# A change to a kernel

A Trainium2 kernel in raw Bass for eight cores. Each change is traced through the code before it is run; then its result is given, and at the end why.

## The inputs

From the reference program:

~~~python
D_MODEL = 1024
BATCH = 8
SEQ = 4096
DEPTH = 2
DEC_BATCH = 8
DEC_SEQ = 32
PAST_LEN = 4096
CHUNK = 64
N_EVEN = (DEPTH + 1) // 2
N_ODD = DEPTH // 2
POOL_GROUPS = 4
POOL_WINDOWS = (2, 4, 8, 16)
POOL_WIDTH = D_MODEL // 2
POOL_GROUP_DIM = POOL_WIDTH // POOL_GROUPS
POOL_HIST = max(POOL_WINDOWS) - 1
ATT_WIDTH = D_MODEL // 2
ATT_HEADS = 8
ATT_HEAD_DIM = ATT_WIDTH // ATT_HEADS
LEFT_CHUNKS = 8
BAND = LEFT_CHUNKS * CHUNK
REL_CLIP = 128
ML_WIDTH = D_MODEL
ML_HEADS = 4
ML_HEAD_DIM = ML_WIDTH // ML_HEADS
EVEN_IN = 2 * POOL_WIDTH + 4 * ATT_WIDTH
ODD_IN = 5 * ML_WIDTH + 2 * ML_HEADS
RMS_EPS = 1e-6
LN_EPS = 1e-6
def setup_inputs(seed: int = 0) -> dict:
    key = jax.random.key(seed)
    ks = jax.random.split(key, 20)
    nrm = jax.random.normal
    f32 = jnp.float32
    cache_rows = min(BAND, PAST_LEN)
    b_i = 0.1 * nrm(ks[16], (N_ODD, ML_HEADS), f32)
    b_f = jnp.linspace(3.0, 6.0, ML_HEADS, dtype=f32)[None, :] + 0.1 * nrm(ks[17], (N_ODD, ML_HEADS), f32)
    return {
        "x_prompt": nrm(ks[0], (BATCH, SEQ, D_MODEL), f32),
        "x_sample": nrm(ks[1], (DEC_BATCH, DEC_SEQ, D_MODEL), f32),
        "cache_pool": nrm(ks[2], (N_EVEN, DEC_BATCH, POOL_HIST, POOL_WIDTH), f32),
        "cache_k": nrm(ks[3], (N_EVEN, DEC_BATCH, cache_rows, ATT_HEADS, ATT_HEAD_DIM), f32),
        "cache_v": nrm(ks[4], (N_EVEN, DEC_BATCH, cache_rows, ATT_HEADS, ATT_HEAD_DIM), f32),
        "state_C": 0.05 * nrm(ks[5], (N_ODD, DEC_BATCH, ML_HEADS, ML_HEAD_DIM, ML_HEAD_DIM), f32),
        "state_n": 0.5 * jnp.abs(nrm(ks[6], (N_ODD, DEC_BATCH, ML_HEADS, ML_HEAD_DIM), f32)),
        "state_m": nrm(ks[7], (N_ODD, DEC_BATCH, ML_HEADS), f32),
        "norm_pre": 1.0 + 0.05 * nrm(ks[8], (DEPTH, D_MODEL), f32),
        "norm_post": 1.0 + 0.05 * nrm(ks[9], (DEPTH, D_MODEL), f32),
        "w_in_even": nrm(ks[10], (N_EVEN, D_MODEL, EVEN_IN), f32) * D_MODEL ** -0.5,
        "w_pool_mix": nrm(ks[11], (N_EVEN, POOL_GROUPS, POOL_GROUP_DIM, POOL_GROUP_DIM), f32) * POOL_GROUP_DIM ** -0.5,
        "pool_scale": 1.0 + 0.1 * nrm(ks[12], (N_EVEN, POOL_WIDTH), f32),
        "rel_bias": 0.5 * nrm(ks[13], (N_EVEN, ATT_HEADS, 2 * REL_CLIP + 1), f32),
        "w_out_even": nrm(ks[14], (N_EVEN, POOL_WIDTH + ATT_WIDTH, D_MODEL), f32) * (POOL_WIDTH + ATT_WIDTH) ** -0.5,
        "w_in_odd": nrm(ks[15], (N_ODD, D_MODEL, ODD_IN), f32) * D_MODEL ** -0.5,
        "b_gate_odd": jnp.concatenate([b_i, b_f], axis=-1),
        "mlstm_norm": 1.0 + 0.05 * nrm(ks[18], (N_ODD, ML_WIDTH), f32),
        "w_out_odd": nrm(ks[19], (N_ODD, ML_WIDTH, D_MODEL), f32) * ML_WIDTH ** -0.5,
    }
~~~

## The kernel

This version passes the check below. Parts that the changes do not touch are left out, as marked.

~~~python
import numpy as np
from contextlib import ExitStack
import concourse.bass as bass
import concourse.mybir as mybir
from concourse.bass_utils import run_bass_kernel_spmd
F32 = mybir.dt.float32
BF16 = mybir.dt.bfloat16
ALU = mybir.AluOpType
AF = mybir.ActivationFunctionType
AX = mybir.AxisListType
D = 1024
T = 4096
NS = 32
NMT = 8
NCH = 32
POOLW = (2, 4, 8, 16)
EPS = 1e-6
class Sig:
    def __init__(self, nc, stack, name, marks, by=1):
        self.name = name
        self.sem = stack.enter_context(nc.semaphore("s_" + name))
        self.marks = marks
        self.by = by
        self.n = 0
        self.layer = 0
# ... lines 26 to 30 left out
    def tick(self, *key):
        self.n += self.by
        self.marks[self.flat(key)] = self.n
        return self.sem, self.by
    def at(self, *key):
        if "second" not in self.marks:
            return self.sem, 1
        return self.sem, self.marks[self.flat(key)]
    def now(self):
        return self.sem, self.n
# ... lines 41 to 44 left out
    def wait_ge(self, sem, value):
        if self.met.get(sem.name, 0) < value:
            self.met[sem.name] = value
            self.e.wait_ge(sem, value)
class Banks:
    def __init__(self, marks, ring, layer=0):
        self.marks = marks
        self.layer = layer
        self.size = ring
        self.area = {}
        self.before = {}
        self.held = {}
        self.n = 0
    def fill(self, key, *areas):
        self.before[key] = [self.held[a] for a in areas if a in self.held]
        for a in areas:
            self.held[a] = key
        self.area[key] = areas
    def ring(self, key):
# ... lines 64 to 76 stand in the diff
    "a_sq", "a_h", "a_bank", "a_tanh", "a_exp", "a_e4", "a_post", "a_kT", "a_m", "a_C", "a_hc", "a_ctr",
    "v_const", "v_e4", "v_hT", "v_V", "v_gate", "v_pool", "v_mix", "v_PT", "v_nrm", "v_att", "v_y",
    "v_m", "v_wv", "v_S", "v_st", "v_C", "v_out", "v_oT", "v_sg",
# ... lines 80 to 86 stand in the diff
W0_COL = {"u": 0, "q": 512, "k": 1024, "V": 1536, "gp": 2048, "ga": 2560}
GROUPS = (((0, 0, 4),), ((-1, 0, 4),), ((-2, 0, 3), (3, 3, 4)), ((-3, 0, 2), (2, 2, 4)), ((-4, 0, 1), (1, 1, 4)))
# ... lines 89 to 93 left out
def l0_order(banks):
    order = []
# ... lines 96 to 98 left out
    def after(n, *s):
        later.append([n, s])
# ... lines 101 to 106 left out
    def dense(item):
        kind = item[0]
        if kind == "call":
            order.extend(s for s in item[1:] if s[0] != "ld" or s[1] < 4 * NMT)
            return
        banks.ring(item)
        order.append(item)
# ... lines 114 to 121 stand in the diff
        return {"hT": 0.45, "mix": 0.25, "call": 0.0, "pool_p": 0.2}.get(item[0], 1.73)
    def in_proj(m):
        items = []
        for j in range(4):
            items.append(("V", m, j))
# ... lines 127 to 154 stand in the diff
                items.append(("out", g, 1))
# ... lines 156 to 164 stand in the diff
        step("sq", g)
        step("h", g)
        step("ld", g + 2)
    for g in (2, 3):
        step("sq", g)
    pending = []
    for r in range(-1, NMT):
        items = round_items(r)
        groups = groups_of(r) if r >= 0 else []
# ... lines 174 to 195 stand in the diff
        dense(item)
    while later:
        passed()
    sample_order(banks, order)
    return order
def pv(banks, order, m, hp, j):
    if j == 0:
        banks.fill(("nd", m, hp), "nd")
    order.append(("pv", m, hp, j))
    if j == 4:
        order.append(("norm", m, hp))
def sample_order(banks, order):
# ... lines 208 to 210 left out
    for blk in range(4):
        banks.ring(("kTc", blk))
        order.append(("kTc", blk))
    banks.ring(("s_cpool",))
    order.append(("s_cpool",))
    for kind in ("u", "q", "k", "gp", "ga"):
# ... lines 217 to 222 stand in the diff
    banks.ring(("s_mix",))
    order.append(("s_mix",))
    for hp in range(4):
        banks.fill(("S", "s", hp, 0), "S")
        banks.fill(("nd", "s", hp), "nd")
        order.append(("s_att", hp))
# ... lines 229 to 235 stand in the diff
def rows_of(c):
    return NS if c == "s" else 128
# ... lines 238 to 241 left out
def l1_order(banks):
    order = []
# ... lines 244 to 250 left out
    def after(n, s):
        later.append([n, s])
    def put(s):
        kind = s[0]
        if kind in ("hT", "kT", "outT", "ctr", "cin"):
            banks.ring(s)
        elif kind in ("q", "gate", "k", "v", "o", "z", "out") and s not in banks.area:
            lead(s)
        elif kind in ("S", "gT"):
# ... lines 260 to 265 left out
        if kind in ("q", "gate", "k", "v", "o", "z", "out"):
# ... lines 267 to 287 left out
    def dense(c):
        r = tile_of(c)
        new = tile_chunks(r)[0] == c
        items = [("gate", r)] if new else []
        items += [("k", c, 0), ("k", c, 1), ("o", c, 0), ("z", c, 0), ("o", c, 1), ("z", c, 1), ("v", c, 0), ("v", c, 1)]
        if new:
            items += [("q", r, fc) for fc in range(8)]
        return items
# ... lines 296 to 376 left out
def build_nc(marks):
    nc = bass.Bass("TRN2", target_bir_lowering=False)
    def din(name, shape):
        return nc.dram_tensor(name, shape, F32, kind="ExternalInput").ap()
    def dout(name, shape):
        return nc.dram_tensor(name, shape, F32, kind="ExternalOutput").ap()
# ... lines 383 to 390 left out
    gpre = din("gpre", [128, 2, 8])
    gpost = din("gpost", [128, 2, D])
# ... lines 393 to 395 left out
    pscale = din("pscale", [128, 4])
# ... lines 397 to 399 left out
    corr = din("corr", [128, 4, 16])
    ident = din("ident", [128, 128])
# ... lines 402 to 420 left out
    x1d = nc.dram_tensor("x1d", [T, D], F32, kind="Internal").ap()
    x1sd = nc.dram_tensor("x1sd", [NS, D], F32, kind="Internal").ap()
    with ExitStack() as st:
        S = {n: Sig(nc, st, n, marks) for n in SIGNALS}
# ... lines 425 to 432 left out
        with ExitStack() as st0:
            def sb0(name, shape, dt=F32):
                return st0.enter_context(nc.sbuf_tensor(name, shape, dt))
# ... lines 436 to 438 left out
            E4 = sb0("E4", [128, 8, 4, 128], BF16)
            kR = sb0("kR", [128, 4, 12, 128], BF16)
            Vr = sb0("Vr", [128, 12, 512], BF16)
            qT = sb0("qT", [128, 2, 4, 512], BF16)
            xr = sb0("xr", [128, 2, D])
            h = sb0("h", [128, 2, D], BF16)
# ... lines 445 to 451 stand in the diff
            mixedT = sb0("mixedT", [128, 9, 512], BF16)
            ex = sb0("ex", [128, 3, 2, 512], BF16)
            tg = sb0("tg", [128, 2, 512])
            rr = sb0("rr", [128, 512])
            ysb = sb0("ysb", [128, D])
            xq = sb0("xq", [128, 2, D])
            junk = sb0("junk", [128, D], BF16)
            identf = sb0("identf", [128, 128])
            identb = sb0("identb", [128, 128], BF16)
            gpre_t = sb0("gpre_t", [128, 2, 8])
            gpost_t = sb0("gpost_t", [128, D])
            wmixb = sb0("wmixb", [128, 4, 128], BF16)
            pscale_t = sb0("pscale_t", [128, 4])
            corr_t = sb0("corr_t", [128, 4, 16])
            twos = sb0("twos", [128, 64], BF16)
            nhalf = sb0("nhalf", [128, 1])
            nb = sb0("nb", [128, 8, 2])
# ... lines 469 to 471 left out
            prs = sb0("prs", [128, 2, 2])
            ostg = tA[:, :, 0:512]
            biasf = xq[:].rearrange("p a (h d q) -> p (a h) d q", d=2, q=128)
            maskf = ysb[:, 0:256].rearrange("p (d q) -> p d q", d=2)
            hTs = tg[:, 0, 0:128].bitcast(BF16).rearrange("p (k t) -> p k t", k=8)
            uTs = tg[:, 0, 128:320].rearrange("p (g t) -> p g t", g=4)
            qTs = tg[:, 0, 320:384].bitcast(BF16).rearrange("p (g t) -> p g t", g=4)
            kTs = tg[:, 0, 384:448].bitcast(BF16).rearrange("p (g t) -> p g t", g=4)
            tgs = tg[:, 1, 0:256].rearrange("p (k g t) -> p k g t", k=2, g=4)
# ... lines 481 to 488 left out
            B = Banks(marks, 4)
            order = l0_order(B)
            gs_all = [(m, hp, j) for m in range(NMT) for hp, j in groups_of(m)]
            ex_slot = {k: n % 3 for n, k in enumerate(gs_all)}
            ex_prev = {k: gs_all[n - 3] if n >= 3 else None for n, k in enumerate(gs_all)}
            def bank(key):
# ... lines 495 to 500 stand in the diff
                q = Seq(e)
                def need_free(key):
                    for sv in B.free(key, S):
                        q.wait_ge(*sv)
                def transposes(key, src, n, nt, done):
# ... lines 506 to 509 left out
                    i.then_inc(*S[done].tick(key))
# ... lines 511 to 529 left out
                for s in order:
# ... lines 531 to 587 left out
                    elif kind == "out" and s[1] != "s":
                        g, hf = s[1:]
# ... lines 590 to 654 left out
            def act0(e):
                q = Seq(e)
                def from_bank(key, out, src):
                    q.wait_ge(*S["pe_bank"].at(key))
                    e.copy(out=out, in_=src).then_inc(*S["a_bank"].tick(key))
# ... lines 660 to 675 stand in the diff
                        q.wait_ge(*S["a_sq"].now())
                        q.wait_ge(*S["a_post"].now())
                        e.activation(out=junk[:], in_=xr[:, g % 2, :], func=AF.Square, scale=1.0 / 32.0, accum_out=ms[:, g:g + 1]).then_inc(*S["a_sq"].tick(g))
                    elif kind == "h":
                        g = s[1]
                        q.wait_ge(*S["g_rs"].at(g))
                        if g >= 2:
                            q.wait_ge(*S["pe_hT"].at("hT", g - 2))
                        e.activation(out=h[:, g % 2, :], in_=xr[:, g % 2, :], func=AF.Copy, scale=rs[:, g:g + 1]).then_inc(*S["a_h"].tick(g))
# ... lines 685 to 742 left out
                    elif kind == "kTc":
                        q.wait_ge(*S["pe_hT"].at(s))
                        src = bank(s).bitcast(BF16).rearrange("p (k t) -> p k t", k=8)[:, 0:4, :]
# ... lines 746 to 749 left out
                    elif kind == "s_feat":
                        src = bank(s)[:, 0:4 * NS].rearrange("p (c t) -> p c t", c=4)
# ... lines 752 to 764 left out
                    elif kind == "s_att":
# ... lines 766 to 770 left out
                        e.activation(out=ex[0:NS, hp % 2, :, 4 * NS:5 * NS], in_=pS[0:NS, :, 4 * NS:5 * NS], func=AF.Exp,
                                     scale=0.125).then_inc(*S["a_exp"].tick("s", hp))
# ... lines 773 to 778 left out
            def tanh_before(s, n):
                return tanhs[tanh_at[s] - n] if tanh_at[s] >= n else None
# ... lines 781 to 787 stand in the diff
                        q.wait_ge(*S["pe_bank"].at("mix", NMT - 1, 3))
                    elif m:
                        q.wait_ge(*S["pe_bank"].at("mix", m - 1, 3))
                    if m == NMT - 1:
                        q.wait_ge(*S["d_o0"].at("v", 3))
                        q.wait_ge(*S["d_o1"].at("k", 3))
# ... lines 794 to 821 stand in the diff
                    q.wait_ge(*S["v_nrm"].now())
                    e.tensor_tensor(out=r, in0=r, in1=gate, op=ALU.mult).then_inc(*S["v_nrm"].tick("rg", m, hp))
                    q.wait_ge(*S["v_nrm"].now())
                    if m == "s" and hp == 0:
                        q.wait_ge(*S["pe_out"].at("out", 4 * NMT - 1, 1))
                    elif m != "s" and m:
# ... lines 828 to 853 stand in the diff
                    if s[0] == "gp":
                        if m:
# ... lines 856 to 864 stand in the diff
                def hT_out(key, out, nt, *ev):
                    q.wait_ge(*S["pe_hT"].at(key))
                    src = bank(key).bitcast(BF16).rearrange("p (k t) -> p k t", k=8)[:, :, 0:nt]
                    e.tensor_tensor(out=out, in0=src, in1=gpre_t[:, 0, :].unsqueeze(2).to_broadcast([128, 8, nt]), op=ALU.mult).then_inc(*S["v_hT"].tick(*ev))
                    B.emptied(key, S["v_hT"], *ev)
# ... lines 870 to 877 stand in the diff
                        q.wait_ge(*S["v_e4"].now())
                    if kind == "hT":
                        g = s[1]
                        hT_out(s, hT[:, :, (g % 4) * 128:(g % 4 + 1) * 128], 128, g)
                    elif kind == "V":
# ... lines 883 to 886 left out
                        e.tensor_copy(out=Vr[:, (4 * m + j) % 12, :], in_=bank(s)).then_inc(*S["v_V"].tick(s))
                        if m < NMT - 1:
# ... lines 889 to 896 stand in the diff
                        q.wait_ge(*S["pe_bank"].at(key))
                        q.wait_ge(*S["v_gate"].at("gp", m, 3))
                        if m:
                            q.wait_ge(*S["pe_out"].at("out", 4 * m - 1, 1))
                        e.scalar_tensor_tensor(out=mixedT[:, g, :], in0=bank(key), scalar=pscale_t[:, g:g + 1], in1=gpT[:, g, :], op0=ALU.mult,
                                               op1=ALU.mult).then_inc(*S["v_mix"].tick(m, g))
                        B.emptied(key, S["v_mix"], m, g)
                    elif kind == "qk":
# ... lines 905 to 911 left out
                        else:
                            i0, i1, d0 = TABLED[j]
                            lo = max(i0, parts(m, j)[0][1])
                            x = ex[:, b, :, lo * 128:i1 * 128].rearrange("p h (i t) -> p h i t", t=128)
                            t = E4[:, h0:h0 + 2, d0 + lo - i0:d0 + i1 - i0, :]
                        e.tensor_tensor(out=x, in0=x, in1=t, op=ALU.mult).then_inc(*S["v_PT"].tick(s[1:]))
# ... lines 918 to 932 stand in the diff
                        q.wait_ge(*S["pe_bank"].at(s))
# ... lines 934 to 940 stand in the diff
                        q.wait_ge(*S["pe_out"].at("out", 4 * NMT - 1, 1))
                        for g in range(4):
                            i = e.scalar_tensor_tensor(out=mixedT[:, g, 0:NS], in0=bank(s)[:, g * NS:(g + 1) * NS], scalar=pscale_t[:, g:g + 1],
                                                       in1=gpT[:, g, 0:NS], op0=ALU.mult, op1=ALU.mult)
                        i.then_inc(*S["v_mix"].tick("s"))
                        B.emptied(s, S["v_mix"], "s")
                    elif kind == "s_att":
# ... lines 948 to 950 left out
                        q.wait_ge(*S["a_e4"].at("s", 1))
# ... lines 952 to 958 left out
            def pool0(e):
                q = Seq(e)
                def sums(m, ut, n):
# ... lines 962 to 964 left out
                    for g in (2, 3):
                        w = POOLW[g]
                        last = ut[:, g, :]
                        base, lo, k, i = 16 - (w - 1), -(w - 1), 1, 0
# ... lines 969 to 972 left out
                        while k < w:
                            lo = lo + k
                            cnt = n - lo
                            hi = base + k
# ... lines 977 to 979 left out
                            last, base, k, i = tB[:, i % 2, :], 0, 2 * k, i + 1
                def rstd(g, nt, col):
                    q.wait_ge(*S["a_sq"].at(g))
                    e.tensor_scalar(out=ms[0:nt, col:col + 1], in0=ms[0:nt, col:col + 1], scalar1=EPS, scalar2=None, op0=ALU.add).then_inc(*S["g_rs"].tick("eps", g))
                    q.wait_ge(*S["g_rs"].now())
                    e.tensor_tensor(out=rs[0:nt, col:col + 1], in0=ms[0:nt, col:col + 1], in1=nhalf[0:nt, :], op=ALU.pow).then_inc(*S["g_rs"].tick(g))
                def post(g, nt, par):
                    q.wait_ge(*S["a_post"].at("out", g, 1))
                    q.wait_ge(*S["g_prs"].now())
                    e.tensor_tensor(out=prs[0:nt, par, 0:1], in0=pms[0:nt, par, 0:1], in1=pms[0:nt, par, 1:2], op=ALU.add).then_inc(*S["g_prs"].tick("sum", g))
                    q.wait_ge(*S["g_prs"].now())
# ... lines 991 to 998 stand in the diff
                e.memset(nhalf[:], -0.5).then_inc(*S["g_set"].tick("nhalf"))
                for kind in ("V", "k", "u", "q", "gp", "ga"):
                    co = W0_COL[kind]
                    e.dma_start(out=W0[:, :, co:co + 512], in_=w0in[:, :, co:co + 512]).then_inc(*S["d_w" + kind].tick(0))
                    if kind == "V":
                        e.memset(uT[:, :, 0:16], 0.0).then_inc(*S["g_set"].tick("uT"))
                        e.memset(twos[:], 2.0).then_inc(*S["g_set"].tick("twos"))
                e.dma_start(out=W0[:, :, 3072:4096], in_=w0out).then_inc(*S["d_wout"].tick(0))
                e.dma_start(out=wmixb[:], in_=wmix).then_inc(*S["d_wmix"].tick(0))
                for s in order:
                    if s[0] == "sq":
                        rstd(s[1], 128, s[1])
                    elif s[0] == "pool":
                        sums(s[1], uT, 512)
                    elif s[0] == "hist":
                        m = s[1]
# ... lines 1015 to 1025 stand in the diff
                        q.wait_ge(*S["pe_pv"].at(NMT - 2, 3, 4))
                        e.dma_start(out=Vr[:, 8:12, :], in_=cv.rearrange("(b p) f -> p b f", p=128)).then_inc(*S["d_cv"].tick(0))
# ... lines 1028 to 1036 stand in the diff
                started = False
                for s in order:
                    kind = s[0]
                    if kind == "ld":
                        g = s[1]
                        if g >= 2:
                            q.wait_ge(*S["a_h"].at(g - 2))
# ... lines 1044 to 1053 stand in the diff
                            e.dma_start(out=biasf[:, 4 * p:4 * p + 4, :, :], in_=biasT[:, 4 * p:4 * p + 4, 0:2, :]).then_inc(*S["d_bias"].tick(p))
                    elif kind == "V" and s[1] == NMT - 1:
                        j = s[2]
                        q.wait_ge(*S["a_bank"].at(s))
                        e.dma_start(out=o_v_p[j * 128:(j + 1) * 128, :], in_=ostg[:, 0, :]).then_inc(*S["d_o0"].tick("v", j))
                    elif kind == "kt":
                        j = s[2]
                        q.wait_ge(*S["a_bank"].at(s))
                        e.dma_start(out=o_k_p[j * 128:(j + 1) * 128, :], in_=ostg[:, 1, :]).then_inc(*S["d_o1"].tick("k", j))
                    elif kind == "pool_p":
                        q.wait_ge(*S["a_bank"].at(s))
                        e.dma_start(out=o_pool_p, in_=ostg[0:15, 0, :]).then_inc(*S["d_o0"].tick("pool_p"))
                    elif kind == "xq":
                        g = s[1]
                        if g >= 2:
                            q.wait_ge(*S["d_y%d" % (g % 2)].at(g - 2))
# ... lines 1070 to 1076 stand in the diff
                    elif kind == "s_x":
                        e.dma_start(out=xr[0:NS, 0, :], in_=xs).then_inc(*S["d_x0"].tick("s"))
                        q.wait_ge(*S["d_y0"].at(4 * NMT - 2))
                        q.wait_ge(*S["d_y1"].at(4 * NMT - 1))
                        e.dma_start(out=biasS_sb, in_=biasS.rearrange("p h d q -> p (h d q)")).then_inc(*S["d_bias"].tick("s"))
                        q.wait_ge(*S["d_o0"].at("pool_p"))
                        e.dma_start(out=ostg[0:15, 0, :], in_=cpool).then_inc(*S["d_o0"].tick("cpool"))
                    elif kind == "s_tok":
                        which = s[1]
                        q.wait_ge(*S["a_bank"].at(s))
                        if which == "ut":
                            e.dma_start(out=o_pool_s, in_=ostg[17:32, 0, :]).then_inc(*S["d_o0"].tick("pool_s"))
                        elif which == "kt":
# ... lines 1090 to 1096 stand in the diff
            with nc.Block() as block:
                block.tensor(pe0)
# ... lines 1099 to 1103 left out
        with ExitStack() as st1:
# ... lines 1105 to 1110 left out
            xr = sb1("xr1", [128, 2, D])
            h = sb1("h1", [128, 2, D], BF16)
            hT = sb1("hT1", [128, 8, 512], BF16)
# ... lines 1114 to 1126 left out
            xq = sb1("xq1", [128, 2, D])
            ysb = sb1("ysb1", [128, D])
            junk = sb1("junk1", [128, D], BF16)
            gpost_t = sb1("gpost1_t", [128, D])
            identf = sb1("identf1", [128, 128])
            identb = sb1("identb1", [128, 128], BF16)
            tri_t = sb1("tri_t", [128, 128])
            gpre_t = sb1("gpre1_t", [128, 2, 8])
# ... lines 1135 to 1149 left out
            prs = sb1("prs1", [128, 2, 2])
# ... lines 1151 to 1178 left out
            def par(r):
                return 1 if r == "s" else r % 2
            def pe1(e):
# ... lines 1182 to 1218 left out
                for s in order1:
# ... lines 1220 to 1257 left out
                    elif kind == "ro":
# ... lines 1259 to 1268 left out
                        for b in range(2):
                            hh = 2 * p + b
# ... lines 1271 to 1309 left out
            def act1(e):
# ... lines 1311 to 1315 left out
                for s in order1:
# ... lines 1317 to 1338 left out
                    elif kind == "k":
                        c, hf = s[1:]
# ... lines 1341 to 1352 left out
                    elif kind in ("o", "z"):
                        c, hf = s[1:]
# ... lines 1355 to 1430 left out
                e.tensor_copy(out=identb[:], in_=identf[:]).then_inc(*S["v_const"].tick("identb1"))
                q.wait_ge(*S["d_c1"].at("consts"))
                e.tensor_scalar(out=bgc[0:4, :], in0=bgc[0:4, :], scalar1=-1.0, scalar2=None, op0=ALU.mult).then_inc(*S["v_const"].tick("nbf"))
                e.tensor_scalar(out=gml_t[:], in0=gml_t[:], scalar1=0.25, scalar2=None, op0=ALU.mult).then_inc(*S["v_const"].tick("gml"))
# ... lines 1435 to 1647 left out
                        e.tensor_tensor(out=a, in0=pms[0:nt, sl2(c), 0:1], in1=pms[0:nt, sl2(c), 1:2], op=ALU.add).then_inc(*S["g_prs"].tick("sum1", c))
                        q.wait_ge(*S["g_prs"].now())
                        e.tensor_scalar(out=a, in0=a, scalar1=EPS, scalar2=None, op0=ALU.add).then_inc(*S["g_prs"].tick("eps1", c))
                        q.wait_ge(*S["g_prs"].now())
                        e.tensor_tensor(out=b, in0=a, in1=nhalf[0:nt, :], op=ALU.pow).then_inc(*S["g_prs"].tick("l1", c))
# ... lines 1653 to 1655 left out
                        e.tensor_tensor(out=x, in0=ysb[0:nt, :], in1=x, op=ALU.add).then_inc(*S["g_res"].tick("l1", c))
# ... lines 1657 to 1735 left out
    corr = np.ones((128, 4, 16), np.float32)
# ... lines 1737 to 1748 left out
        marks = {}
# ... lines 1750 to 1753 left out
    biasT, mask5, biasS, corr = _host_consts(f(rel_bias))
# ... lines 1755 to 1782 left out
    pool_p = gather("pool_p", (15, 512))[None]
# ... lines 1784 to 1789 left out
~~~

## The check

Each version is built for the chip and then run in the instruction-level simulator with its race detector on. The run must end, and the outputs must be finite and agree with the reference within bounds. A version can fail by a data race, a semaphore race, a deadlock, NaN or inf, wrong values, a read of memory that it has not written, or a refusal by the build. The simulator fills memory that was never written with NaN and refuses most reads of bytes that still belong to an earlier tile.

## Change 1, to the kernel above

~~~diff
--- before.py
+++ after.py
@@ -64,13 +64,12 @@
         self.fill(key, self.n % self.size)
         self.n += 1
     def emptied(self, key, sig, *event):
-        self.marks[("emptied", self.layer, key)] = (sig.name,) + event
+        self.marks.setdefault(("emptied", self.layer, key), {})[sig.name] = event
     def free(self, key, sigs):
         out = []
         for k in self.before[key]:
-            ev = self.marks.get(("emptied", self.layer, k))
-            if ev is not None:
-                out.append(sigs[ev[0]].at(*ev[1:]))
+            for name, event in self.marks.get(("emptied", self.layer, k), {}).items():
+                out.append(sigs[name].at(*event))
         return out
 SIGNALS = (
     "pe_hT", "pe_bank", "pe_S", "pe_pv", "pe_out", "pe_kT", "pe_ro", "pe_upd", "pe_outT",
@@ -80,7 +79,7 @@
     "g_set", "g_rs", "g_sum", "g_u", "g_res", "g_prs", "g_ln", "g_zero",
 )
 LOADS = (
-    "d_const", "d_x0", "d_x1", "d_xq0", "d_xq1", "d_y0", "d_y1", "d_o0", "d_o1", "d_bias", "d_mask", "d_small", "d_wmix",
+    "d_ident", "d_gpre", "d_const", "d_x0", "d_x1", "d_xq0", "d_xq1", "d_y0", "d_y1", "d_o0", "d_o1", "d_bias", "d_mask", "d_small", "d_wmix",
     "d_wV", "d_wk", "d_wu", "d_wq", "d_wgp", "d_wga", "d_wout", "d_ck", "d_cv", "d_x1s",
     "d_c1", "d_x10", "d_x11", "d_ctr0", "d_ctr1", "d_n", "d_w1g", "d_w1k", "d_w1o", "d_w1z", "d_w1v", "d_w1q", "d_w1out",
 )
@@ -114,8 +113,10 @@
         passed()
         if kind in ("gp", "ga"):
             after(1, "gate", *item)
-        elif kind == "out" and item[2] == 1:
-            after(1, "post", item[1])
+        elif kind == "out":
+            after(1, "y", *item[1:])
+            if item[2] == 1:
+                after(1, "rms", item[1])
         elif kind == "mix":
             after(1, "mixed", item[1], item[2])
     def cost(item):
@@ -127,28 +128,38 @@
             if m == NMT - 1:
                 items.append(("kt", m, j))
         for kind in ("k", "u", "q", "gp", "ga"):
-            for c in range(3 if kind == "ga" else 4):
+            for c in range(4):
                 items.append((kind, m, c))
             if kind == "u":
                 items.append(("call", ("pool", m)))
-                items.append(("pool_p", m, 0) if m == NMT - 1 else ("call", ("hist", m)))
         if m + 1 < NMT:
             g = 4 * (m + 1)
             for at, what in ((4, (("sq", g),)), (6, (("sq", g + 1),)), (9, (("h", g), ("ld", g + 2))), (12, (("h", g + 1), ("ld", g + 3))),
                              (17, (("sq", g + 2),)), (20, (("sq", g + 3),))):
                 items.insert(at, ("call",) + what)
         return items
+    def spread_pool(m, items):
+        at = items.index(("call", ("pool", m))) + 1
+        for g in range(4):
+            at += 1
+            items.insert(at, ("call", ("pooled", m, g)) + ((("hist", m),) if g == 3 and m < NMT - 1 else ()))
+            at += 1
+        if m == NMT - 1:
+            items.insert(at, ("pool_p", m, 0))
     def round_items(r):
         items = []
-        if 0 <= r < NMT:
-            items.append(("ga", r, 3))
-        for j in range(4):
-            if r + 1 < NMT:
-                g = 4 * (r + 1) + j
-                items.append(("hT", g))
-                if j < 2:
-                    items.append(("call", ("h", g + 2), ("ld", g + 4)))
-            if r >= 1:
+        new = in_proj(r + 1) if r + 1 < NMT else []
+        if new:
+            spread_pool(r + 1, new)
+        g0 = 4 * (r + 1)
+        if new:
+            n = 4 if r + 1 == NMT - 1 else 2
+            first, new = new[:n], new[n:]
+            items.extend([("hT", g0), ("call", ("h", g0 + 2), ("ld", g0 + 4)), ("hT", g0 + 1), ("call", ("h", g0 + 3), ("ld", g0 + 5))])
+            items.extend(first)
+            items.extend([("hT", g0 + 2), ("hT", g0 + 3)])
+        if r >= 1:
+            for j in range(4):
                 g = 4 * (r - 1) + j
                 items.append(("call", ("xq", g)))
                 items.append(("out", g, 0))
@@ -156,9 +167,7 @@
         if 0 <= r < NMT:
             for g in range(4):
                 items.append(("mix", r, g))
-        if r + 1 < NMT:
-            items.extend(in_proj(r + 1))
-        return items
+        return items + new
     for g in (0, 1):
         step("ld", g)
     for g in (0, 1):
@@ -174,22 +183,26 @@
         total = sum(cost(i) for i in items)
         done = 0.0
         spread = len(groups) if r + 1 < NMT else 8
+        def take():
+            item = items.pop(0)
+            while item[0] == "out" and pending and pending[0][0] < r:
+                pv(banks, order, *pending.pop(0))
+            dense(item)
+            return cost(item)
         for n, (hp, j) in enumerate(groups):
             banks.fill(("S", r, hp, j), "S")
             step("qk", r, hp, j)
-            if n == 0:
-                done += cost(items[0])
-                dense(items.pop(0))
-                if pending:
+            if n < 2:
+                done += take()
+                if len(pending) == 2:
                     pv(banks, order, *pending.pop(0))
             while items and done < total * (n + 1) / spread - 0.2:
-                done += cost(items[0])
-                dense(items.pop(0))
-            if pending:
+                done += take()
+            if len(pending) == 2:
                 pv(banks, order, *pending.pop(0))
             pending.append((r, hp, j))
         while items:
-            dense(items.pop(0))
+            take()
     while pending:
         pv(banks, order, *pending.pop(0))
     for item in round_items(NMT):
@@ -217,6 +230,8 @@
         banks.ring(("s_feat", kind))
         order.append(("s_feat", kind))
     order.append(("s_pool",))
+    for g in range(4):
+        order.append(("s_pooled", g))
     for kind in ("ut", "kt", "V"):
         banks.ring(("s_tok", kind))
         order.append(("s_tok", kind))
@@ -229,7 +244,8 @@
     for hf in range(2):
         banks.ring(("out", "s", hf))
         order.append(("out", "s", hf))
-    order.append(("post", "s"))
+        order.append(("y", "s", hf))
+    order.append(("rms", "s"))
 CHUNKS = ["s"] + list(range(NCH))
 def tile_of(c):
     return "s" if c == "s" else c // 4
@@ -445,7 +461,7 @@
             hT = sb0("hT", [128, 8, 512], BF16)
             uT = sb0("uT", [128, 4, 528])
             gpT = sb0("gpT", [128, 4, 512], BF16)
-            gaT = sb0("gaT", [128, 4, 512], BF16)
+            gaT = sb0("gaT", [128, 5, 512], BF16)
             pooledT = sb0("pooledT", [128, 4, 512], BF16)
             tA = sb0("tA", [128, 2, 528])
             tB = sb0("tB", [128, 2, 528])
@@ -495,6 +511,8 @@
                 return pD[:, B.area[key][0], :]
             def att_chunk(m, hp):
                 return 4 + hp if hp or m % 2 == 0 else 8
+            def gate_chunk(m, c):
+                return 4 if c == 3 and m % 2 else c
             def w_of(kind):
                 return S["d_w" + {"kt": "k", "ut": "u"}.get(kind, kind)].at(0)
             def pe0(e):
@@ -660,16 +678,22 @@
                     B.emptied(key, S["a_bank"], *key)
                 def square_out(key, nt, par):
                     q.wait_ge(*S["pe_out"].at(key))
+                    before = key[1] - 2 if key[1] != "s" else 4 * NMT - 2
+                    if before >= 0:
+                        q.wait_ge(*S["g_prs"].at("sum", before))
                     q.wait_ge(*S["a_sq"].now())
                     q.wait_ge(*S["a_post"].now())
                     e.activation(out=junk[0:nt, 0:512], in_=bank(key)[0:nt, :], func=AF.Square, scale=1.0 / 32.0,
                                  accum_out=pms[0:nt, par, key[2]:key[2] + 1]).then_inc(*S["a_post"].tick(key))
-                q.wait_ge(*S["v_e4"].at("nb"))
-                for hh in range(8):
-                    q.wait_ge(*S["d_bias"].at(1))
-                    e.activation(out=E4[:, hh, 1:3, :], in_=biasf[:, hh, :, :], func=AF.Exp, bias=nb[:, hh, 0:1], scale=1.0).then_inc(*S["a_e4"].tick(hh))
+                e4_done = False
                 for s in order:
                     kind = s[0]
+                    if kind == "gp" and not e4_done:
+                        e4_done = True
+                        q.wait_ge(*S["v_e4"].at("nb"))
+                        q.wait_ge(*S["d_bias"].at(1))
+                        for hh in range(8):
+                            e.activation(out=E4[:, hh, 1:3, :], in_=biasf[:, hh, :, :], func=AF.Exp, bias=nb[:, hh, 0:1], scale=1.0).then_inc(*S["a_e4"].tick(hh))
                     if kind == "sq":
                         g = s[1]
                         q.wait_ge(*S["d_x%d" % (g % 2)].at(g))
@@ -781,7 +805,7 @@
             biasS_sb = xq[:].rearrange("p a f -> p (a f)")[:, 0:1280]
             def dve0(e):
                 q = Seq(e)
-                def pool(m, ut, n, first):
+                def pool(m):
                     q.wait_ge(*(S["a_bank"].at("u", m, 3) if m != "s" else S["a_bank"].at("s_feat", "u")))
                     if m == "s":
                         q.wait_ge(*S["a_bank"].at("s_cpool"))
@@ -794,28 +818,28 @@
                     elif m == "s":
                         q.wait_ge(*S["d_o0"].at("pool_p"))
                         q.wait_ge(*S["pe_bank"].at("s_cpool"))
-                    for g, w in enumerate(POOLW):
-                        last = ut[:, g, :]
-                        if g < 2:
-                            base, lo, k, i = 16 - (w - 1), -(w - 1), 1, 0
-                            while k < w:
-                                lo = lo + k
-                                cnt = n - lo
-                                hi = base + k
-                                q.wait_ge(*S["v_pool"].now())
-                                e.tensor_tensor(out=tA[:, i % 2, 0:cnt], in0=last[:, hi:hi + cnt], in1=last[:, hi - k:hi - k + cnt],
-                                                op=ALU.add).then_inc(*S["v_pool"].tick("sum", m, g, i))
-                                last, base, k, i = tA[:, i % 2, :], 0, 2 * k, i + 1
+                def pooled(m, g, ut, n, first):
+                    w = POOLW[g]
+                    last = ut[:, g, :]
+                    if g < 2:
+                        base, lo, k, i = 16 - (w - 1), -(w - 1), 1, 0
+                        while k < w:
+                            lo = lo + k
+                            cnt = n - lo
+                            hi = base + k
                             q.wait_ge(*S["v_pool"].now())
-                        else:
-                            q.wait_ge(*S["g_sum"].at(m, g))
-                            last = tB[:, 0 if g == 2 else 1, :]
-                        if first:
-                            q.wait_ge(*S["d_const"].at(5))
-                            e.tensor_tensor(out=last[:, 0:16], in0=last[:, 0:16], in1=corr_t[:, g, :], op=ALU.mult).then_inc(*S["v_pool"].tick("corr", m, g))
-                            q.wait_ge(*S["v_pool"].now())
-                        e.scalar_tensor_tensor(out=pooledT[:, g, 0:n], in0=last[:, 0:n], scalar=1.0 / w, in1=ut[:, g, 16:16 + n], op0=ALU.mult,
-                                               op1=ALU.subtract).then_inc(*S["v_pool"].tick(m, g))
+                            e.tensor_tensor(out=tA[:, i % 2, 0:cnt], in0=last[:, hi:hi + cnt], in1=last[:, hi - k:hi - k + cnt],
+                                            op=ALU.add).then_inc(*S["v_pool"].tick("sum", m, g, i))
+                            last, base, k, i = tA[:, i % 2, :], 0, 2 * k, i + 1
+                        q.wait_ge(*S["v_pool"].now())
+                    else:
+                        q.wait_ge(*S["g_sum"].at(m, g))
+                        last = tB[:, 0 if g == 2 else 1, :]
+                    if first:
+                        e.tensor_tensor(out=last[:, 0:16], in0=last[:, 0:16], in1=corr_t[:, g, :], op=ALU.mult).then_inc(*S["v_pool"].tick("corr", m, g))
+                        q.wait_ge(*S["v_pool"].now())
+                    e.scalar_tensor_tensor(out=pooledT[:, g, 0:n], in0=last[:, 0:n], scalar=1.0 / w, in1=ut[:, g, 16:16 + n], op0=ALU.mult,
+                                           op1=ALU.subtract).then_inc(*S["v_pool"].tick(m, g))
                 def norm(m, hp, n, r, gate, out, key):
                     q.wait_ge(*S["pe_pv"].at(*key))
                     e.reciprocal(out=r, in_=pDn[:, 0:n]).then_inc(*S["v_nrm"].tick("rc", m, hp))
@@ -828,26 +852,27 @@
                         q.wait_ge(*S["pe_out"].at("out", 4 * m - 1, 1) if hp else S["pe_out"].at("out", 4 * m - 5, 1) if m >= 2 else S["v_nrm"].now())
                     e.tensor_tensor(out=out, in0=pN[:, 0:n], in1=r, op=ALU.mult).then_inc(*S["v_att"].tick(m, hp))
                     B.emptied(("nd", m, hp), S["v_att"], m, hp)
-                def post(g, nt, par):
-                    q.wait_ge(*S["g_prs"].at(g))
+                def y(g, hf, nt):
+                    key = ("out", g, hf)
+                    q.wait_ge(*S["a_post"].at(key))
                     if g == "s":
                         q.wait_ge(*S["g_res"].at(4 * NMT - 1))
                     elif g:
                         q.wait_ge(*S["g_res"].at(g - 1))
-                    for hf in range(2):
-                        key = ("out", g, hf)
-                        e.scalar_tensor_tensor(out=ysb[0:nt, hf * 512:(hf + 1) * 512], in0=bank(key)[0:nt, :], scalar=prs[0:nt, par, 1:2],
-                                               in1=gpost_t[0:nt, hf * 512:(hf + 1) * 512], op0=ALU.mult, op1=ALU.mult).then_inc(*S["v_y"].tick(g, hf))
-                        B.emptied(key, S["v_y"], g, hf)
-                q.wait_ge(*S["d_const"].at(0))
+                    e.tensor_tensor(out=ysb[0:nt, hf * 512:(hf + 1) * 512], in0=bank(key)[0:nt, :], in1=gpost_t[0:nt, hf * 512:(hf + 1) * 512],
+                                    op=ALU.mult).then_inc(*S["v_y"].tick(g, hf))
+                    B.emptied(key, S["v_y"], g, hf)
+                q.wait_ge(*S["d_ident"].at(0))
                 e.tensor_copy(out=identb[:], in_=identf[:]).then_inc(*S["v_const"].tick("identb"))
-                q.wait_ge(*S["d_small"].at(0))
-                e.tensor_scalar(out=nb[:], in0=nb[:], scalar1=-1.0, scalar2=None, op0=ALU.mult).then_inc(*S["v_e4"].tick("nb"))
-                q.wait_ge(*S["d_const"].at(5))
-                e.tensor_scalar(out=pscale_t[:], in0=pscale_t[:], scalar1=0.5, scalar2=None, op0=ALU.mult).then_inc(*S["v_const"].tick("pscale"))
-                q.wait_ge(*S["d_mask"].at(0))
-                for d in (0, 3):
-                    e.tensor_copy(out=E4[:, :, d, :], in_=maskf[:, 1, :].unsqueeze(1).to_broadcast([128, 8, 128])).then_inc(*S["v_e4"].tick("mask", d))
+                q.wait_ge(*S["d_gpre"].at(0))
+                def tables():
+                    q.wait_ge(*S["d_const"].at("all"))
+                    e.tensor_scalar(out=pscale_t[:], in0=pscale_t[:], scalar1=0.5, scalar2=None, op0=ALU.mult).then_inc(*S["v_const"].tick("pscale"))
+                    q.wait_ge(*S["d_small"].at(0))
+                    e.tensor_scalar(out=nb[:], in0=nb[:], scalar1=-1.0, scalar2=None, op0=ALU.mult).then_inc(*S["v_e4"].tick("nb"))
+                    q.wait_ge(*S["d_mask"].at(0))
+                    for d in (0, 3):
+                        e.tensor_copy(out=E4[:, :, d, :], in_=maskf[:, 1, :].unsqueeze(1).to_broadcast([128, 8, 128])).then_inc(*S["v_e4"].tick("mask", d))
                 def gate(s):
                     m, c = s[1:]
                     q.wait_ge(*S["a_tanh"].at(s))
@@ -856,9 +881,10 @@
                             q.wait_ge(*S["v_mix"].at(m - 1, 3))
                         out = gpT[:, c, :]
                     else:
-                        if m:
-                            q.wait_ge(*S["v_nrm"].at("rg", m - 1, c))
-                        out = gaT[:, c, :]
+                        before = m - 2 if c == 3 else m - 1
+                        if before >= 0:
+                            q.wait_ge(*S["v_nrm"].at("rg", before, c))
+                        out = gaT[:, gate_chunk(m, c), :]
                     e.scalar_tensor_tensor(out=out, in0=tg[:, tanh_slot(s), :], scalar=1.0, in1=bank(s), op0=ALU.add,
                                            op1=ALU.mult).then_inc(*S["v_gate"].tick(s))
                     B.emptied(s, S["v_gate"], *s)
@@ -870,8 +896,11 @@
                 e4_done = False
                 for s in order:
                     kind = s[0]
-                    if kind == "qk" and not e4_done:
+                    if s == ("pooled", 0, 0):
+                        tables()
+                    elif kind == "qk" and not e4_done:
                         e4_done = True
+                        q.wait_ge(*S["v_const"].now())
                         q.wait_ge(*S["a_e4"].at(7))
                         e.tensor_tensor(out=E4[:, :, 1, :], in0=E4[:, :, 1, :], in1=maskf[:, 0, :].unsqueeze(1).to_broadcast([128, 8, 128]),
                                         op=ALU.mult).then_inc(*S["v_e4"].tick("d0"))
@@ -889,8 +918,10 @@
                             B.emptied(s, S["v_V"], *s)
                     elif kind == "gate":
                         gate(s[1:])
-                    elif kind == "pool":
-                        pool(s[1], uT, 512, s[1] == 0)
+                    elif kind == "pooled":
+                        if s[2] == 0:
+                            pool(s[1])
+                        pooled(s[1], s[2], uT, 512, s[1] == 0)
                     elif kind == "mixed":
                         m, g = s[1:]
                         key = ("mix", m, g)
@@ -918,15 +949,15 @@
                     elif kind == "norm":
                         m, hp = s[1:]
                         q.wait_ge(*S["v_gate"].at("ga", m, hp))
-                        norm(m, hp, 512, rr[:, :], gaT[:, hp, :], mixedT[:, att_chunk(m, hp), :], (m, hp, 4))
-                    elif kind == "post":
-                        post(s[1], 128 if s[1] != "s" else NS, s[1] % 2 if s[1] != "s" else 0)
+                        norm(m, hp, 512, rr[:, :], gaT[:, gate_chunk(m, hp), :], mixedT[:, att_chunk(m, hp), :], (m, hp, 4))
+                    elif kind == "y":
+                        y(s[1], s[2], 128 if s[1] != "s" else NS)
                     elif kind == "s_hT":
                         hT_out(s, hTs[:, :, :], NS, "s")
                     elif kind == "s_feat" and s[1] in ("gp", "ga"):
                         q.wait_ge(*S["a_tanh"].at(s))
                         src = bank(s)[:, 0:4 * NS].rearrange("p (c t) -> p c t", c=4)
-                        e.scalar_tensor_tensor(out=(gpT if s[1] == "gp" else gaT)[:, :, 0:NS], in0=tgs[:, 0 if s[1] == "gp" else 1, :, :], scalar=1.0, in1=src,
+                        e.scalar_tensor_tensor(out=(gpT if s[1] == "gp" else gaT)[:, 0:4, 0:NS], in0=tgs[:, 0 if s[1] == "gp" else 1, :, :], scalar=1.0, in1=src,
                                                op0=ALU.add, op1=ALU.mult).then_inc(*S["v_gate"].tick(s))
                         B.emptied(s, S["v_gate"], *s)
                     elif kind == "s_tok" and s[1] == "V":
@@ -934,7 +965,9 @@
                         q.wait_ge(*S["v_pool"].now())
                         e.tensor_copy(out=Vs, in_=bank(s)[0:NS, :]).then_inc(*S["v_V"].tick("s"))
                     elif kind == "s_pool":
-                        pool("s", uTs, NS, False)
+                        pool("s")
+                    elif kind == "s_pooled":
+                        pooled("s", s[1], uTs, NS, False)
                     elif kind == "s_mix":
                         q.wait_ge(*S["pe_bank"].at(s))
                         q.wait_ge(*S["v_gate"].at("s_feat", "gp"))
@@ -991,8 +1024,11 @@
                     e.tensor_scalar(out=prs[0:nt, par, 0:1], in0=prs[0:nt, par, 0:1], scalar1=EPS, scalar2=None, op0=ALU.add).then_inc(*S["g_prs"].tick("eps", g))
                     q.wait_ge(*S["g_prs"].now())
                     e.tensor_tensor(out=prs[0:nt, par, 1:2], in0=prs[0:nt, par, 0:1], in1=nhalf[0:nt, :], op=ALU.pow).then_inc(*S["g_prs"].tick(g))
-                def residual(g, nt, x):
+                def residual(g, nt, par, x):
                     q.wait_ge(*S["v_y"].at(g, 1))
+                    q.wait_ge(*S["g_prs"].now())
+                    e.tensor_scalar(out=ysb[0:nt, :], in0=ysb[0:nt, :], scalar1=prs[0:nt, par, 1:2], scalar2=None, op0=ALU.mult).then_inc(*S["g_res"].tick("scale", g))
+                    q.wait_ge(*S["g_res"].now())
                     e.tensor_tensor(out=x, in0=ysb[0:nt, :], in1=x, op=ALU.add).then_inc(*S["g_res"].tick(g))
                 def load_w(name, dst, cols):
                     e.dma_start(out=W0[:, :, cols], in_=dst).then_inc(*S[name].tick(0))
@@ -1015,11 +1051,11 @@
                         q.wait_ge(*S["v_pool"].at(m, 3))
                         q.wait_ge(*S["g_sum"].now())
                         e.tensor_copy(out=uT[:, :, 1:16], in_=uT[:, :, 513:528]).then_inc(*S["g_u"].tick(m))
-                    elif s[0] == "post" and s[1] != "s":
+                    elif s[0] == "rms" and s[1] != "s":
                         g = s[1]
                         post(g, 128, g % 2)
                         q.wait_ge(*S["d_xq%d" % (g % 2)].at(g))
-                        residual(g, 128, xq[:, g % 2, :])
+                        residual(g, 128, g % 2, xq[:, g % 2, :])
                     elif s[0] == "s_x":
                         q.wait_ge(*S["a_h"].at(4 * NMT - 1))
                         e.dma_start(out=ckb, in_=ck.rearrange("(b p) f -> p b f", p=128)).then_inc(*S["d_ck"].tick(0))
@@ -1028,9 +1064,9 @@
                         rstd("s", NS, 32)
                     elif s[0] == "s_pool":
                         sums("s", uTs, NS)
-                    elif s[0] == "post":
+                    elif s[0] == "rms":
                         post("s", NS, 0)
-                        residual("s", NS, xr[0:NS, 0, :])
+                        residual("s", NS, 0, xr[0:NS, 0, :])
                 fence(q, 0)
             def sp0(e):
                 q = Seq(e)
@@ -1044,10 +1080,10 @@
                         e.dma_start(out=xr[:, g % 2, :], in_=xp[g * 128:(g + 1) * 128, :]).then_inc(*S["d_x%d" % (g % 2)].tick(g))
                     if kind == "sq" and not started:
                         started = True
-                        e.dma_start(out=identf[:], in_=ident).then_inc(*S["d_const"].tick(0))
-                        for n, (dst, src) in enumerate(((gpre_t[:], gpre), (gpost_t[:], gpost[:, 0, :]), (pscale_t[:], pscale), (corr_t[:], corr))):
-                            q.wait_ge(*S["d_const"].now())
-                            e.dma_start(out=dst, in_=src).then_inc(*S["d_const"].tick(n + 2))
+                        e.dma_start(out=identf[:], in_=ident).then_inc(*S["d_ident"].tick(0))
+                        e.dma_start(out=gpre_t[:], in_=gpre).then_inc(*S["d_gpre"].tick(0))
+                        for dst, src in ((pscale_t[:], pscale), (corr_t[:], corr), (gpost_t[:], gpost[:, 0, :])):
+                            e.dma_start(out=dst, in_=src).then_inc(*S["d_const"].tick("all"))
                         e.dma_start(out=nb[:], in_=biasT[:, :, 2, 0:2]).then_inc(*S["d_small"].tick(0))
                         e.dma_start(out=maskf, in_=mask5[:, 0:5:4, :]).then_inc(*S["d_mask"].tick(0))
                         for p in range(2):
@@ -1070,7 +1106,7 @@
                         else:
                             q.wait_ge(*S["a_e4"].at(7))
                         e.dma_start(out=xq[:, g % 2, :], in_=xp[g * 128:(g + 1) * 128, :]).then_inc(*S["d_xq%d" % (g % 2)].tick(g))
-                    elif kind == "post" and s[1] != "s":
+                    elif kind == "rms" and s[1] != "s":
                         g = s[1]
                         q.wait_ge(*S["g_res"].at(g))
                         e.dma_start(out=x1d[g * 128:(g + 1) * 128, :], in_=xq[:, g % 2, :]).then_inc(*S["d_y%d" % (g % 2)].tick(g))
@@ -1090,7 +1126,7 @@
                             e.dma_start(out=o_k_s, in_=ostg[0:NS, 1, :]).then_inc(*S["d_o1"].tick("k_s"))
                         else:
                             e.dma_start(out=o_v_s, in_=ostg[0:NS, 0, :]).then_inc(*S["d_o0"].tick("v_s"))
-                    elif kind == "post":
+                    elif kind == "rms":
                         q.wait_ge(*S["g_res"].at("s"))
                         e.dma_start(out=x1sd, in_=xr[0:NS, 0, :]).then_inc(*S["d_x1s"].tick("out"))
                 fence(q, 0)
~~~

### Trace

1. The hunks, in order:
   - `emptied` and `free` now keep a dict of signals per bank key.
   - `LOADS` gains `d_ident` and `d_gpre`.
   - `post` becomes `y` (per half) plus `rms`.
   - `ga` chunk 3 moves into its own `in_proj`. `spread_pool` emits four `pooled` steps.
   - `round_items` puts the first V items between the hT items. `pending` grows to two, with `take`.
   - The sample order gains `s_pooled`, `y` and `rms`.
   - `gaT` gets 5 chunks and `gate_chunk`.
   - `square_out` gains a wait on `g_prs`. E4's exp moves to the first `gp`.
   - DVE gets `pool`/`pooled`, `y` and `tables`. Pool's `residual` scales `ysb`.
   - SP's constant loads lose their serial waits.

2. `emptied`: could a dict lose or invent an event? `setdefault(...)[sig.name] = event` keeps one event per signal, and `free` waits on all of them. An `out` bank has two readers. `y` has `q.wait_ge(*S["a_post"].at(key))` before its read, so ACT's square is finished first. Releasing on `v_y` therefore covers both readers, and ACT and DVE do not meet in that bank.

3. Constants: three DMAs tick `d_const` under the key "all", so the mark ends at 48. They are in flight together. The Trainium skill's DMA page warns that intermediate values of a shared semaphore prove nothing, but the wait is for the full 48, which needs all three. `identb` waits on `d_ident`. `hT_out`'s `gpre_t` is covered by the DVE wait on `d_gpre`. `corr_t`, `pscale_t` and `gpost_t` are covered by `tables`, which runs before the first `corr` multiply and before every `y`.

4. When does `tables` run relative to ACT's E4? For m=0 the list after insertions has `pool` at 16, a call at 17 and q0 at 18. `spread_pool` puts `pooled` 0 at 18, 1 at 20, 2 at 22 and 3 at 24, all before `gp`. ACT at the first `gp` waits `v_e4("nb")`. DVE reaches that after `u` chunk 3, which ACT evacuated earlier in the order. There is no cycle. `mixed` reads `pscale_t` after the first `qk`, where `v_const.now()` is waited on.

5. `pooled`: the `tA` sums wait `v_pool.now()` before each write. `pool(m)`'s waits run at g=0, before the first write. `mix(r,3)` comes before the rest of `new`, so the wait on `mix, m-1, 3` points backwards. `hist` is in the same call as `pooled` 3, after it, and waits `v_pool.at(m, 3)`. `pool_p` for m=7 follows `pooled` 3.

6. hT and V: hT(g0), hT(g0+1), V0, V1, hT(g0+2), hT(g0+3). V j needs only token tile j; for m=7 the first four are V0, kt0, V1, kt1, also tiles 0 and 1. Would PE wait for tile 3 before V0? That PE line is left out, so nothing printed shows a cycle. Overwriting `hT` columns is safe against the last tile's `ga` 3: the transposes follow it on PE, matmuls complete in program order by the Trainium skill's TensorE page, and `hT_out` waits `pe_hT`.

7. `ex` ring of 3 with two pending: at the qk with index n, pending holds n-2 and n-1, so pv n-3 is already in the order. At a round boundary, n=0 pops N-2 and n=1 pops N-1; qk N+1 needs N-2, which holds. In round 7 the first taken `out` flushes both, leaving fewer in flight.

8. `Vr` slot of V(m,j) is (4m+j)%12, whose earlier tile is read by pv of tile m-2. Taking a full 20 groups, round r has total cost about 1.8 + 13.84 + 1 + 41.5 = 58.2. At n=0 the target is 2.71, so hT, hT, V0 (2.63) and V1 (4.36) go out, while pv(r-1,3,4) is popped at n=1, after them.

9. If DVE's V copy waits for that pv (its wait is in left-out lines 883-886), can PE still reach it? PE then does qk(r,0,1), which needs ACT's exp of (r,0,0), and hT(g0+2), which takes hT(g0)'s bank, already emptied. The pv itself needs `v_PT(r-1,3,4)`, issued by DVE in the round before. Nothing there needs the blocked V copy, so it drains. For m=7 the sequence is V0, kt0, V1 on distinct banks, with the same result.

10. `gaT`: gate(ga,m,c) with c<3 waits `rg` of (m-1,c) on DVE's own queue, so that norm must come earlier in the order. Gate 2 is emitted once ga 3 is taken; done before it is 56.5, giving n=19. Norm(r,2) follows pv group 14, popped at n=16. Gate 1 comes at n=18 against n=11. Chunk 3 alternates slots 3 and 4 and waits on m-2: for m=2 slot 3, norm(0,3), emitted by n=1 of round 1. Norm reads through the same `gate_chunk`. The sample writes `0:4`.

11. `mixedT`: norm(m,1) waits `out(4m-1,1)`. The last out is taken at n=6, norm(r,1) at n=11. In round 7 (total 14.84, spread 8) it is also n=6. `take` flushes norm(r-1,3) before the first out of tile r-1. Groups of tile 0 may be fewer, but that round has no outs; the exact `groups_of` is left out.

12. Output chain: y(g,0) lands after out(g,1); where out(g+1,0) stands in the same round, y(g,1) and rms(g) land after it. y(g+1,0) waits `g_res(g)`, and `rms(g)` depends on `a_post`, earlier y and xq(g). xq(g) waits `d_y(g-2)`, issued at rms(g-2), which precedes it. So no cycle.

13. `ysb`: Pool waits `v_y(g,1)` and `g_prs.now()`, scales in place, waits `g_res.now()`, then adds and ticks g. DVE's next `y` waits that final tick, not "scale". `prs` column 1 is rewritten two tiles later, after the scale was waited on. Now that `y` no longer waits for `prs`, might ACT overwrite `pms` early? `square_out` waits `g_prs("sum", g-2)`; for "s" that is 30, parity 0, matching. `maskf` in `ysb` was last read by DVE's `d0` multiply, before any `y`.

14. Arithmetic: out*gpost*rstd then plus x is the old product reordered. Pool's operands are all SBUF, with no PSUM. SBUF grows by 1 KiB; no total can be formed.

15. The riskiest new access is Pool's in-place scaling of `ysb` between two `y` steps; it closes with `q.wait_ge(*S["g_res"].at(g - 1))`. The early V items depend on unprinted PE and DVE waits, the main residue of doubt. No printed line leads to a failure, so the forecast is a pass.

Verdict before the run: it passes the check (chance of passing: 77 in 100).

### Result

The version passed the check. It also gave the right result on a Trainium2 chip.

## Why change 1 passed

A near version failed with a data race:

~~~text
RaceCondition: Single-core race (core 0)
WRITE(pms) without proper synchronization with prior op READ(pms) which is Pool instruction #56, but this WRITE is only synchronized with Pool instructions through #54.
Prior Instruction I-7612 :  PL TensorTensor out=[dt.float32@prs_set:[[4, 128], [1, 1]]] in=[dt.float32@pms_set:[[4, 128], [1, 1]], dt.float32@pms_set+1:[[4, 128], [1, 1]]] op=AluOpType.add  update:S[s_g_prs]++1
Current Instruction I-5098 : ACT Activation out=[dt.bfloat16@junk_set:[[1024, 128], [1, 512]], dt.float32@pms_set:[[4, 128], [1, 1]]] in=[dt.float32@pD_set+1024:[[2048, 128], [1, 512]], 0, 0.03125, 0] func=ActivationFunctionType.Square  update:S[s_a_post]++1
~~~

From that version to this one:

~~~diff
--- before.py
+++ after.py
@@ -133,6 +133,4 @@
             if kind == "u":
                 items.append(("call", ("pool", m)))
-                if m == NMT - 1:
-                    items.append(("pool_p", m, 0))
         if m + 1 < NMT:
             g = 4 * (m + 1)
@@ -147,4 +145,6 @@
             items.insert(at, ("call", ("pooled", m, g)) + ((("hist", m),) if g == 3 and m < NMT - 1 else ()))
             at += 1
+        if m == NMT - 1:
+            items.insert(at, ("pool_p", m, 0))
     def round_items(r):
         items = []
@@ -184,20 +184,24 @@
         done = 0.0
         spread = len(groups) if r + 1 < NMT else 8
+        def take():
+            item = items.pop(0)
+            while item[0] == "out" and pending and pending[0][0] < r:
+                pv(banks, order, *pending.pop(0))
+            dense(item)
+            return cost(item)
         for n, (hp, j) in enumerate(groups):
             banks.fill(("S", r, hp, j), "S")
             step("qk", r, hp, j)
             if n < 2:
-                done += cost(items[0])
-                dense(items.pop(0))
+                done += take()
                 if len(pending) == 2:
                     pv(banks, order, *pending.pop(0))
             while items and done < total * (n + 1) / spread - 0.2:
-                done += cost(items[0])
-                dense(items.pop(0))
+                done += take()
             if len(pending) == 2:
                 pv(banks, order, *pending.pop(0))
             pending.append((r, hp, j))
         while items:
-            dense(items.pop(0))
+            take()
     while pending:
         pv(banks, order, *pending.pop(0))
@@ -675,4 +679,7 @@
                 def square_out(key, nt, par):
                     q.wait_ge(*S["pe_out"].at(key))
+                    before = key[1] - 2 if key[1] != "s" else 4 * NMT - 2
+                    if before >= 0:
+                        q.wait_ge(*S["g_prs"].at("sum", before))
                     q.wait_ge(*S["a_sq"].now())
                     q.wait_ge(*S["a_post"].now())
~~~

The risky spot is `pms`. Before the change, DVE's `post` waited `q.wait_ge(*S["g_prs"].at(g))` before the `v_y` tick that freed an `out` bank. With a ring of 4, that wait reached the square for tile g+2 of the same round. In the old order an `hT` stood before each tile's two `out` items up to round 6, so out(g+1,1) took the bank of out(g,0), and PE issued it before out(g+2,0). Where no `hT` stands between, as in the new order, out(g+2,0) takes that bank itself. Either way ACT's square into the same `pms` parity came transitively after Pool's sum for tile g.

The change replaces that by `y`, which waits only `a_post` and `g_res` of g-1. The bank can now be freed while Pool has still to read `pms` for tile g. The added `q.wait_ge(*S["g_prs"].at("sum", before))`, with `before` = g-2 (30 for "s"), restores the order.

The near version lacks those lines. Its other differing lines, the place of `pool_p` and the flush in `take`, put no wait on `g_prs`. Its message names Pool's add I-7612 reading both `pms` columns and ACT's Square I-5098 writing column 0 from bank 2 (offset 1024 fp32 elements), ordered only through Pool instruction #54, not #56. The numbers fit the first tile of a round's `out` items: just before its sum Pool runs the `hist` copy (#55), and before that the `g_rs` power of the previous round's last `sq` (#54). ACT's `h` had waited for that power, so #54 is not a `g_res`.

The deciding rule, from the code and the message: a write by another engine must wait for the earlier reader's own tick or for a tick that is ordered after it, as the old `v_y` chain was. The other side, `a_post` before the sum, is kept in Pool's `post`. Nothing printed says whether the near version was run on a chip.

The trace in hindsight. The forecast was right. Step 13 decided it: it asked whether ACT could overwrite `pms` once `y` no longer waited for `prs`, and closed it with the `g_prs` "sum" wait, parity and tile 30 correct. Step 7 is false at "the first taken `out` flushes both": in round 7 the first `take` pops the `xq` call, `len(pending) == 2` then pops one, and the first `out` flushes the single one left. The conclusion holds. Recounts of 58.2, 2.71, n=19, n=18 and n=6 agree. Steps 6, 8, 9, 10 and 11 rested partly on left-out PE and DVE waits or `groups_of`; step 13's `d0` multiply is printed, but that it is the last reader of `maskf` rests on left-out lines too. The pass settles the doubt about the early V items for this schedule.

To carry over. When a consumer's wait is dropped or moved so that a bank is freed earlier, check which other small buffers that wait ordered transitively, and look for a direct wait on their reader's tick.
